# A change to a kernel

A Trainium2 kernel in raw Bass. Each change is traced through the code before it is run; then its result is given, and at the end why.

## The inputs

From the reference program:

~~~python
D_MODEL = 1024
BATCH = 1
SEQ = 512
DEPTH = 1
HEAD_DIM = 128
MIX_WIDTH = D_MODEL
GDN_WIDTH = MIX_WIDTH // 2
RET_WIDTH = MIX_WIDTH - GDN_WIDTH
GDN_HEADS = GDN_WIDTH // HEAD_DIM
RET_HEADS = RET_WIDTH // HEAD_DIM
SHORT_CONV = 4
FFN_CONV = 3
D_FF = ((8 * D_MODEL // 3 + 255) // 256) * 256
CHUNK = 64
RET_ROPE_BASE = 10000.0
EPS = 1e-6
IN_SPLITS = (GDN_WIDTH, GDN_WIDTH, GDN_WIDTH, GDN_WIDTH, GDN_HEADS, GDN_HEADS,
             RET_WIDTH, RET_WIDTH, RET_WIDTH, RET_WIDTH)
IN_COLS = 4 * GDN_WIDTH + 2 * GDN_HEADS + 4 * RET_WIDTH
DEPTH_2 = 2
HEAD_DIM_2 = 64
Q_HEADS = 8
KV_HEADS = 2
GROUP = Q_HEADS // KV_HEADS
ATTN_WIDTH = Q_HEADS * HEAD_DIM_2
KV_WIDTH = KV_HEADS * HEAD_DIM_2
WINDOW = 128
BLOCK = 128
POOL_WIDTH = D_MODEL - ATTN_WIDTH
POOL_WINDOWS = (2, 4, 8, 16)
POOL_GROUPS = len(POOL_WINDOWS)
POOL_GC = POOL_WIDTH // POOL_GROUPS
EVEN_IN = ATTN_WIDTH + 2 * KV_WIDTH + ATTN_WIDTH + POOL_WIDTH + POOL_WIDTH
CONV_WIDTH = D_MODEL
CONV_K = 31
def setup_inputs(seed=0):
    out = dict(first_inputs(seed))
    for name, value in second_inputs(seed + 1).items():
        if name != "x":
            out[name + "_2"] = value
    return out
def setup_inputs(seed=0):
    import zlib
    import numpy as np
    out = dict(_drawn_inputs(seed))
    spreads = {}
    factors = {'gdn_norm_w': 4.504, 'mlp_norm_w': 2.939, 'a_sinks_2': 3.802, 'c_ln_b_2': 4.766}
    for name, (base, spread) in spreads.items():
        noise = np.random.default_rng([zlib.crc32(name.encode()), seed]).standard_normal(out[name].shape)
        drawn = base * np.exp(spread * noise) if base else spread * noise
        out[name] = __import__('jax').numpy.asarray(drawn.astype(out[name].dtype))
    for name, factor in factors.items():
        out[name] = (out[name] * factor).astype(out[name].dtype)
    return out
~~~

## The kernel

This version passes the check below. Parts that the changes do not touch are left out, as marked.

~~~python
import math
from contextlib import ExitStack
import numpy as np
import concourse.bass as bass
from concourse import mybir
P = 128
S = 512
D = 1024
KT = D // P
NB = S // P
H = 4
GW = H * P
# ... lines 13 to 16 left out
LN_EXP_SET = 6
# ... lines 18 to 28 left out
MUL, ADD, SUB = ALU.mult, ALU.add, ALU.subtract
# ... lines 30 to 37 left out
U1, U2, U3, U4, U5, U6, U7, U8 = 0, 32, 40, 84, 108, 126, 134, 158
UNITS = 166
M1, M2, M3, M4, M5, M6, M7, M8 = 0, 32, 40, 84, 92, 110, 118, 142
PAIRS = UNITS // 2
FILL = {1: 0, 2: 1, 3: 2, 5: 3, 6: 4, 7: 5, 8: 6}
PE_TAPS = [4, 5, 5, 5, 5, 5, 6, 6]
REST_BANK = [4, 5, 7, 6]
# ... lines 45 to 50 stand in the diff
        if 0 <= n - 2 * q < 8:
            return q + (n - 2 * q) % 4, (n - 2 * q) // 4
    return n // 2, n % 2
def halves_when_done(u):
# ... lines 55 to 63 left out
def split_when_free(p):
    return 4 * p - 2 if 2 * (p - 2) in QUADS else 4 * (p - 1)
def loads_before(p):
    n = 0
# ... lines 68 to 75 stand in the diff
        base = (nc.sbuf_base + 31) // 32 * 32
        def at(name, shape, dt, off):
            return nc.alloc_sbuf_tensor_at(name, shape, dt, offset=base + off)
        def sem(name):
            return ctx.enter_context(nc.semaphore(name))
# ... lines 81 to 85 left out
        G = 204800
        IDENT = at("ident", [P, P], F32, G)
        ONES = at("ones", [P, P], F32, G + 512)
        RSTD = at("rstd", [P, S], F32, G + 1024)
        ACC = at("acc", [P, S], F32, G + 3072)
# ... lines 91 to 95 left out
        CB = at("const_bias", [P, 4], F32, G + 7232)
# ... lines 97 to 100 left out
        XTOK = at("x_tok", [P, NB, D], F32, AR + 32768)
# ... lines 102 to 138 left out
        BETA = SM[:, 3, :]
# ... lines 140 to 170 left out
        AS = at("att_small", [P, 8, 8], F32, A3 + 82368)
# ... lines 172 to 177 left out
        CV = at("conv", [P, KT, S], F32, A3 + 17344)
        GT3 = at("gate3", [P, KT, S], F32, A3 + 57344)
        DG = at("tap_diag", [P, sum(PE_TAPS), P], F32, AR + 16384)
        ABUF = at("a_buf", [P, 4, S], F32, A3 + 41920)
        CT = at("c_t", [P, 2, S], F32, A3 + 50112)
        REST = at("x_by_token", [P, NB, D], F32, A3)
        YTOK = at("y_by_token", [P, NB, D], F32, A3 + 57344)
# ... lines 185 to 190 stand in the diff
        bank_free = sem("bank_free")
        op_src, op_hi, op_lo = sem("op_src"), sem("op_hi"), sem("op_lo")
        sq_ready, acc_done = sem("sq_ready"), sem("acc_done")
        stat_filled, rstd_ready = sem("stat_filled"), sem("rstd_ready")
# ... lines 195 to 228 left out
        pt_filled, pt_ready = sem("pt_filled"), sem("pt_ready")
        ov_filled, ov_taken = sem("att_o_filled"), sem("att_o_taken")
        pool_ready, py_filled, py_taken = sem("pooled_ready"), sem("pool_y_filled"), sem("pool_y_taken")
        ff_prod, ff_hi, ff_lo = sem("ff_product"), sem("ff_hi"), sem("ff_lo")
# ... lines 233 to 241 stand in the diff
        rest_filled, rest_taken, ot_ready = sem("x_t_filled"), sem("x_t_taken"), sem("out_ready")
        block = ctx.enter_context(nc.Block())
        def f32(ap):
            return ap.bitcast(F32)
# ... lines 246 to 249 left out
        def _(sp):
# ... lines 251 to 326 left out
            with sp.Fori(0, 2) as i:
                for j in range(6):
                    sp.wait_ge(w_lo, i * 24 + 4 * (U4 // 2 + j - 1))
                    g = j % 3
                    pair(0, j % 2, w_down, i * 512 + 256 * (j // 3), r0=g * D, n=8 if g < 2 else 6)
# ... lines 332 to 361 left out
            for p in range(U7 // 2, U7 // 2 + 8):
# ... lines 363 to 368 left out
                if j == 2:
                    sp.wait_ge(op_src, 40)
                    sp.dma_start(WPOST[:, :], a["post_norm_2"][1:2, :].broadcast_to([P, D])) \
                        .then_inc(wpost_in, 16)
            for p in range(U7 // 2 + 8, U8 // 2):
                free_slot(p)
                pair(p, p % 2, w7, 2 * D + (p - U7 // 2 - 8) * 256)
            w8 = a["c_w_out_2"][0]
            for p in range(U8 // 2, PAIRS):
                free_slot(p)
                j = p - U8 // 2
# ... lines 380 to 406 left out
        def _(gp):
            def split_lo(n, later=0):
                gp.wait_ge(w_hi, later + n + 1)
                nc.gpsimd.tensor_tensor(ring_half(WL, n), raw_half(n), f32(ring_half(WH, n)), SUB) \
# ... lines 411 to 417 left out
            nc.gpsimd.memset(ONES[:, :], 1.0).then_inc(ones_ready, 1)
            nc.gpsimd.memset(CB[:, 0:1], EPS).then_inc(ones_ready, 1)
            nc.gpsimd.memset(CB[:, 1:2], math.log(P ** -0.5)).then_inc(ones_ready, 1)
            nc.gpsimd.memset(CB[:, 2:3], 1.0).then_inc(ones_ready, 1)
# ... lines 422 to 424 left out
            gp.wait_ge(gb_ready, 1)
            gp.wait_ge(c2_in, 96)
# ... lines 427 to 430 left out
            gp.wait_ge(dexp, 1)
# ... lines 432 to 434 left out
            gp.wait_ge(m_ready, 1)
# ... lines 436 to 439 left out
            for level in range(5):
                unit(19 + level)
                for c in range(NB):
                    gp.wait_ge(txp_filled, 4 * level + c + 1)
# ... lines 444 to 446 left out
            with gp.Fori(0, 11) as i:
                for j in range(8):
                    split_lo(2 * U3 + j, i * 8)
            def add_squares(st, k0, k1):
                if k0 == 0:
                    gp.wait_ge(rstd_ready, st)
                for k in range(k0, k1):
                    gp.wait_ge(sq_ready, 8 * st + k + 1)
                    if k == 0:
                        nc.gpsimd.tensor_copy(ACC[:, :], SQ3[:, 0, :]).then_inc(acc_done, 1)
                    else:
                        gp.wait_ge(acc_done, 8 * st + k)
                        nc.gpsimd.tensor_tensor(ACC[:, :], ACC[:, :], SQ3[:, k % 2, :], ADD) \
                            .then_inc(acc_done, 1)
            for u in range(U4, UNITS):
                for q, st in ((U5, 3), (U7, 5)):
                    if u == q + 1:
                        add_squares(st, 0, SPLIT_AT[0])
                    if u == q + 2:
                        add_squares(st, SPLIT_AT[1], SPLIT_AT[2])
                split_lo(2 * u)
                for q, st in ((U5, 3), (U7, 5)):
                    if u == q + 1:
                        add_squares(st, SPLIT_AT[0], SPLIT_AT[1])
                    if u == q + 2:
                        add_squares(st, SPLIT_AT[2], KT)
                n = u - 2 - U7
                if 0 <= n < 24:
                    if n == 0:
                        gp.wait_ge(rstd_ready, 6)
                    gp.wait_ge(bank_free, M7 + n + 1)
# ... lines 478 to 483 stand in the diff
                        gp.wait_ge(half_done, 2 * U7)
                        gp.wait_ge(par_ready, 4)
                    n0, n1 = sum(PE_TAPS[:k]), sum(PE_TAPS[:k + 1])
                    nc.gpsimd.tensor_tensor(DG[:, n0:n1, :],
# ... lines 488 to 491 left out
        def _(act):
            steps = [0]
            def table(n):
                nc.scalar.add_instruction(mybir.InstLoadActFuncSet(
                    name=nc.get_next_instruction_name(), act_func_set_id=n,
                    engine=mybir.EngineType.Activation, ins=[], outs=[]))
            def step(ins):
                steps[0] += 1
                ins.then_inc(achain, 1)
                act.wait_ge(achain, steps[0])
            def split_hi(n, i=None):
# ... lines 503 to 512 left out
                nc.scalar.activation(ring_half(WH, n), raw_half(n), ACT.Copy).then_inc(w_hi, 1)
            def splits(u):
                if u not in QUADS:
                    split_hi(2 * u + 3)
                if u not in QUADS and u + 1 not in QUADS:
                    split_hi(2 * u + 4)
            def operand_hi(src, dst, scale):
# ... lines 520 to 538 stand in the diff
            for k in range(KT):
                act.wait_ge(op_src, k + 1)
                operand_hi(XT[:, k, :], XA[:, k, 0, :], vec("attn_norm_w", k))
                square(0, k, XT[:, k, :], SC[:, 2 + k % 2, :])
                if k % 2 == 1 and k < 7:
# ... lines 544 to 548 left out
            def values(c):
                act.wait_ge(tok_filled, 2 * c + 2)
                for h in range(H):
                    nc.scalar.activation(VB[:, h, :], PS[:, 5, h * P:(h + 1) * P], ACT.Copy,
                                         scale=BETA[:, 4 * c + h:4 * c + h + 1]).then_inc(tokv_ready, 1)
            def new_values(c):
                act.wait_ge(u_filled, c + 1)
                nc.scalar.activation(UU[:, :, :], PS[:, 7, :].rearrange("p (h v) -> p h v", h=H), ACT.Copy) \
                    .then_inc(u_ready, 1)
            def outputs(c):
                act.wait_ge(so_filled, 2 * c + 1)
                nc.scalar.activation(KQ[:, :, 1, c * P:(c + 1) * P],
                                     PS[:, 6, :].rearrange("p (h i) -> p h i", h=H), ACT.Copy) \
                    .then_inc(o_ready, 1)
            def weights_t(c):
                act.wait_ge(nw_filled, c)
                nc.scalar.activation(NW[:, :, :], PS[:, 6, :].rearrange("p (h c) -> p h c", h=H), ACT.Copy) \
                    .then_inc(nw_ready, 1)
            def ret_out(h):
                act.wait_ge(ro_filled, h + 1)
                nc.scalar.activation(RV[:, h, :, :].rearrange("p b i -> p (b i)"), PS[:, 6, :], ACT.Copy) \
                    .then_inc(ro_ready, 1)
            def ret_norm(r):
                table(LN_EXP_SET)
                act.wait_ge(rssq_filled, r + 1)
                rr = RR[:, 2 * r:2 * r + 2, :]
                step(nc.scalar.activation(rr, MX[:, 0:2, :], ACT.Ln, bias=CB[:, 0:1], scale=1.0 / P))
                nc.scalar.activation(rr, rr, ACT.Exp, scale=-0.5).then_inc(rr_ready, 1)
# ... lines 577 to 579 left out
            for u in range(U1, U2):
                splits(u)
                if u == 0:
                    stat(0)
                if 1 <= u <= 12:
                    tile_silu(u - 1)
                if u == 12:
                    act.wait_ge(silu_done, 8)
                    nc.scalar.activation(SQ4[:, :, :], KQ[:, :, 0, :], ACT.Square).then_inc(sqk, 1)
                    table(LN_EXP_SET)
                    act.wait_ge(sp_in, 1)
                    step(nc.scalar.activation(SPM, SPM, ACT.Exp))
                    step(nc.scalar.activation(SPM, SPM, ACT.Ln, bias=CB[:, 2:3]))
                    step(nc.scalar.activation(ALD[:, 0:4], ALD[:, 0:4], ACT.Exp))
                    nc.scalar.activation(SPB, SPB, ACT.Exp, scale=-1.0).then_inc(sp_done, 1)
                    act.wait_ge(ssq_filled, 1)
                    step(nc.scalar.activation(R4[:, :, :], MX, ACT.Ln, bias=CB[:, 0:1]))
                    nc.scalar.activation(R4[:, :, :], R4[:, :, :], ACT.Exp, scale=-0.5).then_inc(r4_ready, 1)
                    nc.scalar.activation(SQ4[:, :, :], KQ[:, :, 1, :], ACT.Square).then_inc(sqk, 1)
                if u == 13:
                    act.wait_ge(ssq_filled, 2)
                    act.wait_ge(kq_normed, 1)
                    step(nc.scalar.activation(R4[:, :, :], MX, ACT.Ln, bias=CB[:, 0:1]))
                    nc.scalar.activation(R4[:, :, :], R4[:, :, :], ACT.Exp, scale=-0.5, bias=CB[:, 1:2]) \
                        .then_inc(r4_ready, 1)
                if u == 14:
                    act.wait_ge(gc_ready, 1)
                    nc.scalar.activation(EGC, GC, ACT.Exp).then_inc(eb_ready, 1)
                    act.wait_ge(gcb_filled, 1)
                    nc.scalar.activation(EB[:, :, :].rearrange("p a i -> p (a i)"),
                                         MX.rearrange("p b s -> p (b s)"), ACT.Exp).then_inc(eb_ready, 1)
                    act.wait_ge(dmm_ready, 1)
                    nc.scalar.activation(T[:, :, :], T[:, :, :], ACT.Exp).then_inc(dexp, 1)
                    act.wait_ge(dmm_ready, 2)
                    nc.scalar.activation(M[:, :, :], M[:, :, :], ACT.Exp, scale=-1.0).then_inc(dexp, 1)
                if u == 17:
                    act.wait_ge(tt_filled, 1)
                    nc.scalar.activation(TT[:, :, :].rearrange("p a i -> p (a i)"),
                                         MX.rearrange("p b s -> p (b s)"), ACT.Copy).then_inc(tt_ready, 1)
# ... lines 619 to 622 left out
                if u == 25:
                    act.wait_ge(ro_ready, 4)
                    nc.scalar.activation(RR[:, :, :], RV[:, :, :, :].rearrange("p h b i -> p h (b i)"),
                                         ACT.Square).then_inc(rsq_ready, 1)
# ... lines 627 to 646 left out
                if u == 31:
# ... lines 648 to 657 left out
                    nc.scalar.activation(RR[:, :, :], KQ[:, :, 1, :], ACT.Square).then_inc(rsq_ready, 1)
# ... lines 659 to 665 left out
            nc.scalar.activation(RR[:, :, :], RR[:, :, :], ACT.Exp, scale=-0.5).then_inc(rr_ready, 1)
# ... lines 667 to 682 left out
            with act.Fori(0, 11) as i:
                for j in range(4):
# ... lines 685 to 689 left out
                    else:
                        act.wait_ge(ff_prod, i * 2 + j - 1)
                        nc.scalar.activation(ACTS[:, bass.ds(i * 2 + (j - 2), 1), 0, :]
                                             .rearrange("p a s -> p (a s)"), PRODF[:, j - 2, :], ACT.Copy) \
                            .then_inc(ff_hi, 1)
            for u in range(U4, U5 + 1):
                if u > U4 and (u - U4) % 6 == 0:
                    for k in (2 * ((u - U4) // 6) - 2, 2 * ((u - U4) // 6) - 1):
                        act.wait_ge(bank_free, M4 + k + 1)
                        square(2, k, RES[:, k, :], SQ4B[:, k % 2, :])
                if u < U5:
                    splits(u)
            stat(2)
            for k in range(KT):
# ... lines 704 to 707 left out
                square(3, k, RES[:, k, :], SQ3[:, k % 2, :])
            def probs(j):
                act.wait_ge(sc_ready, j + 1)
                lo = P if j < 2 else 0
                for t in range(4):
                    nc.scalar.activation(SB[:, j % 2, t, lo:256], SB[:, j % 2, t, lo:256], ACT.Exp,
                                         bias=AS[:, 1, t:t + 1], accum_out=AS[:, 2, t:t + 1]) \
                        .then_inc(p_exp, 1)
                nc.scalar.activation(AS[:, 3, 0:4], AS[:, 3, 0:4], ACT.Exp).then_inc(p_exp, 1)
            for u in range(U5, U6):
                splits(u)
                if u == U5:
                    stat(3)
                j = u - (U5 + 6)
                if j == 0:
                    act.wait_ge(vt_filled, 1)
                    nc.scalar.activation(VS[:, :, :], PS[:, 7, :].rearrange("p (b d) -> p b d", b=NB),
                                         ACT.Copy).then_inc(vt_ready, 1)
                if 1 <= j <= 8:
                    act.wait_ge(pt_filled, j)
                    lo = 1 if j - 1 < 2 else 0
                    nc.scalar.activation(PTS[:, :, lo:2, :],
                                         PS[:, 6:8, :].rearrange("p b (t w i) -> p (b t) w i", t=2, w=2)
                                         [:, :, lo:2, :], ACT.Copy).then_inc(pt_ready, 1)
                if 0 <= j < 8:
                    probs(j)
                if 1 <= j <= 8:
                    b, kv = (j - 1) // 2, (j - 1) % 2
                    act.wait_ge(ov_filled, j)
                    nc.scalar.activation(MIXF[kv * HD2:(kv + 1) * HD2, 0:4, b * P:(b + 1) * P],
                                         PS[kv * HD2:(kv + 1) * HD2, 6, :]
                                         .rearrange("p (t i) -> p t i", t=4), ACT.Copy).then_inc(ov_taken, 1)
                if j == 9:
                    act.wait_ge(py_filled, 1)
                    for g in range(4):
                        nc.scalar.activation(PL[:, g, :], MX[:, g, :], ACT.Copy,
                                             scale=vec("pool_scale", g)).then_inc(py_taken, 1)
# ... lines 745 to 762 left out
            for u in range(U6, U7):
                splits(u)
                k = u - U6
                if k >= 1:
                    act.wait_ge(bank_free, M6 + k)
                    square(4, k - 1, Y[:, k - 1, :], SQ3[:, (k - 1) % 2, :])
            act.wait_ge(bank_free, M6 + KT)
            square(4, KT - 1, Y[:, KT - 1, :], SQ3[:, 1, :])
            stat(4)
            for k in range(KT):
# ... lines 773 to 776 left out
                square(5, k, RES[:, k, :], SQ3[:, k % 2, :])
            stat(5)
            def activate(n):
# ... lines 780 to 782 left out
                if n < 16:
                    t = ABUF[:, n % 4, :]
# ... lines 785 to 787 left out
            for u in range(U7, U8):
# ... lines 789 to 791 left out
                    activate(n - 1)
                if 4 <= n < 16:
                    act.wait_ge(glu_ready, n // 2 - 1)
                act.wait_ge(half_done, halves_when_done(u))
                nc.scalar.activation(ABUF[:, n % 4, :] if n < 16 else GT3[:, n - 16, :],
# ... lines 797 to 806 stand in the diff
                    nc.scalar.activation(CV[:, k, :], CV[:, k, :], ACT.Silu, bias=vec("ln_b", k)) \
                        .then_inc(ln_done, 1)
                if k >= 1:
                    act.wait_ge(op_src, 40 + k)
                    operand_hi(CV[:, k - 1, :], XB[:, k - 1, 0, :], 1.0)
                if k >= 3:
                    split_hi(2 * U8 + k + 1)
            def x_by_token(k):
                act.wait_ge(rest_filled, k + 1)
                nc.scalar.activation(REST[:, :, k * P:(k + 1) * P],
                                     PS[:, REST_BANK[k % 4], :].rearrange("p (b f) -> p b f", b=NB),
                                     ACT.Copy).then_inc(rest_taken, 1)
            def squares_by_token(g):
                for b in range(NB):
                    if b < NB - 1:
                        act.wait_ge(y_done, 3 * g + b + 1)
                    else:
                        act.wait_ge(half_done, 2 * U8 + 8 * (g + 1))
                    if 4 * g + b >= 2:
                        act.wait_ge(ysq_done, 4 * g + b - 1)
                    nc.scalar.activation(CT[:, b % 2, :], PS[:, (M8 + b) % 4, :], ACT.Square,
                                         accum_out=AS[:, 0, 4 * g + b:4 * g + b + 1]).then_inc(ysq_done, 1)
            for k in range(4):
                x_by_token(k)
                if k % 2 == 1:
                    split_hi(2 * U8 + 10 + k // 2)
            squares_by_token(0)
            for k in range(4):
                split_hi(2 * U8 + 12 + k)
# ... lines 836 to 838 left out
            nc.scalar.activation(AS[:, 2, 0:4], AS[:, 1, 0:4], ACT.Sqrt, bias=CB[:, 0:1], scale=1.0 / D) \
                .then_inc(ysd_ready, 1)
        @block.vector
        def _(dve):
# ... lines 843 to 845 left out
            def step(ins):
                steps[0] += 1
                ins.then_inc(dchain, 1)
                dve.wait_ge(dchain, steps[0] if late[0] is None else late[0] + steps[0])
            def tile_done(u):
                dve.wait_ge(half_done, halves_when_done(u))
            def operand_lo(f, src, dst_lo, dst_hi, scale=1.0):
                dve.wait_ge(op_hi, f + 1)
# ... lines 854 to 861 stand in the diff
                    dve.wait_ge(acc_done, n)
                    v.tensor_tensor(ACC[:, :], ACC[:, :], sq, ADD).then_inc(acc_done, 1)
            MX16 = MX.rearrange("p b (h i) -> p (b h) i", h=H)
            def lastdim(ap):
# ... lines 866 to 883 left out
            def conv_tile(u):
# ... lines 885 to 887 left out
                v.tensor_tensor(x[:, 3:3 + S], PS[:, u % 4, :], RSTD[:, :], MUL).then_inc(bank_free, 1)
                dve.wait_ge(bank_free, u + 1)
                step(v.tensor_scalar(d, x[:, 3:3 + S], GCW[:, 3, t:t + 1], None, MUL))
                for i in (2, 1):
                    step(v.scalar_tensor_tensor(out=d, in0=x[:, i:i + S], scalar=GCW[:, i, t:t + 1],
                                                in1=d, op0=MUL, op1=ADD))
                v.scalar_tensor_tensor(out=d, in0=x[:, 0:S], scalar=GCW[:, 0, t:t + 1], in1=d,
                                       op0=MUL, op1=ADD).then_inc(conv_ready, 1)
            SWAP = [i ^ 1 for i in range(32)]
            def rotate_tile(u):
# ... lines 898 to 905 left out
                v.tensor_tensor(d, d, SC[:, u % 2, :], ADD).then_inc(rot_ready, 1)
            def level(l):
# ... lines 908 to 917 left out
                for c in range(NB):
                    dve.wait_ge(txp_filled, 4 * l + c + 1)
                    u_ = half(TT[:, 4 * c:4 * c + 4, :], 1)
                    ins = v.tensor_tensor(u_, u_, part(4 + c, 256), SUB)
                    if l < 5:
                        t_ = half(T[:, 4 * c:4 * c + 4, :], 0)
                        ins = v.tensor_tensor(t_, t_, part(4 + c, 0), SUB)
# ... lines 925 to 943 left out
            def state(c):
                dve.wait_ge(so_filled, 2 * c + 2)
                for h in range(H):
# ... lines 947 to 949 left out
                    else:
                        ins = v.scalar_tensor_tensor(out=ST8[:, h, :], in0=ST8[:, h, :],
                                                     scalar=EB[:, 4 * c + h, P - 1:P], in1=ps,
                                                     op0=MUL, op1=ADD)
                ins.then_inc(s_ready, 1)
            for u in range(U1, U2):
                if u == 8:
                    dve.wait_ge(x_kept, 16)
                if u == 3:
                    tile_done(u)
                    dve.wait_ge(ab_filled, 1)
                    v.tensor_tensor(AB[:, :], PS[0:8, 7, :], RSTD[0:8, :], MUL).then_inc(ab_rows, 1)
# ... lines 962 to 990 left out
                if u == 14:
# ... lines 992 to 994 left out
                    v.tensor_tensor(TT[:, :, :], MX16, lastdim(GC), SUB).then_inc(x1_ready, 1)
# ... lines 996 to 1001 left out
                if u == 16:
# ... lines 1003 to 1009 left out
                    v.scalar_tensor_tensor(out=T[:, :, :], in0=T[:, :, :], scalar=-1.0,
                                           in1=IDENT[:, :].unsqueeze(1).broadcast_to([P, 16, P]),
                                           op0=MUL, op1=ADD).then_inc(t2_ready, 1)
# ... lines 1013 to 1020 left out
                if u == 0:
                    dve.wait_ge(rstd_ready, 1)
# ... lines 1023 to 1035 left out
                else:
                    v.tensor_tensor(GT[:, u - 24, :], PS[:, u % 4, :], RSTD[:, :], MUL).then_inc(bank_free, 1)
                if u == 1:
# ... lines 1039 to 1041 left out
                    v.tensor_tensor(ABL[:, :, :], ABR[:, :, :], f32(ABH[:, :, :]), SUB).then_inc(ab_split, 1)
# ... lines 1043 to 1079 left out
            dve.wait_ge(rstd_ready, 2)
            base_steps = steps[0]
            PER = 10
            with dve.Fori(0, 11) as i:
                late[0] = i * PER
                for j in range(4):
# ... lines 1086 to 1090 left out
                    v.tensor_tensor(x[:, 3:3 + S], PS[:, j, :], RSTD[:, :], MUL).then_inc(bank_free, 1)
# ... lines 1092 to 1103 left out
                for j in range(2):
# ... lines 1105 to 1107 left out
                    v.tensor_tensor(act_lo, PRODF[:, j, :], f32(act_hi), SUB).then_inc(ff_lo, 1)
# ... lines 1109 to 1111 left out
            for k in range(KT):
                tile_done(U4 + 6 * (k // 2) + 4 + k % 2)
                v.tensor_tensor(RES[:, k, :], PS[:, (M4 + k) % 4, :], RES[:, k, :], ADD).then_inc(bank_free, 1)
# ... lines 1115 to 1117 left out
            dve.wait_ge(rstd_ready, 3)
            for k in range(KT + 1):
                if k < KT:
                    v.scalar_tensor_tensor(out=RES[:, k, :], in0=RES[:, k, :], scalar=vec("final_norm_w", k),
                                           in1=RSTD[:, :], op0=MUL, op1=MUL).then_inc(op_src, 1)
# ... lines 1123 to 1145 left out
            def pool(g):
                src = UPD[:, 0, :]
                for i in range(g + 1):
                    dst = UPD[:, 1 + i % 2, :]
                    sh = 1 << i
                    step(v.tensor_tensor(dst[:, 16:], src[:, 16:], src[:, 16 - sh:16 + S - sh], ADD))
                    src = dst
                step(v.scalar_tensor_tensor(out=PL[:, g, :], in0=src[:, 16:], scalar=0.5 ** (g + 1),
                                            in1=UPD[:, 0, 16:], op0=MUL, op1=SUB))
                step(v.tensor_tensor(src[:, 16:32], src[:, 16:32], ITAB[:, g, :], MUL))
                v.tensor_tensor(PL[:, g, 0:16], src[:, 16:32], UPD[:, 0, 16:32], SUB).then_inc(pool_ready, 1)
            dve.wait_ge(ali_in, 64)
            for u in range(U5, U6):
# ... lines 1159 to 1163 left out
                if n == 0:
                    dve.wait_ge(rstd_ready, 4)
# ... lines 1166 to 1168 left out
                v.tensor_tensor(dst, bank, RSTD[:, :], MUL).then_inc(bank_free, 1)
# ... lines 1170 to 1186 left out
            def post(st, name, f, yt):
                dve.wait_ge(rstd_ready, st + 1)
                first = steps[0]
                for k in range(KT + 2):
                    if k < KT:
                        v.scalar_tensor_tensor(out=yt[:, k % 2, :], in0=Y[:, k, :], scalar=vec(name, k),
                                               in1=RSTD[:, :], op0=MUL, op1=MUL).then_inc(dchain, 1)
                        steps[0] += 1
                    if 1 <= k <= KT:
                        dve.wait_ge(dchain, first + k)
                        v.tensor_tensor(RES[:, k - 1, :], RES[:, k - 1, :], yt[:, (k - 1) % 2, :], ADD) \
# ... lines 1198 to 1215 left out
            def taps(n, tiles):
                for _ in range(n):
# ... lines 1218 to 1223 left out
                    d = (CV[:, k, :], CT[:, k % 2, :])[chain]
                    if i <= own + 1 and (i > 1 or k > 0):
                        dve.wait_ge(dchain, last_of_chain[chain] if i <= own else max(last_of_chain))
                    if i == own + 1:
                        v.tensor_tensor(CV[:, k, :], CV[:, k, :], CT[:, k % 2, :], ADD).then_inc(cv_ready, 1)
                        continue
                    if i == own:
                        dve.wait_ge(cv_filled, k + 1)
                        ins = v.tensor_tensor(d, d, PS[:, 4 + k % 3, :], ADD)
                    elif i == 0:
                        ins = v.tensor_scalar(d, GLU[:, k, i:i + S], DCW[:, i, k:k + 1], vec("dw_b", k), MUL, ADD)
                    elif i == 1:
                        ins = v.tensor_scalar(d, GLU[:, k, i:i + S], DCW[:, i, k:k + 1], None, MUL)
                    else:
                        ins = v.scalar_tensor_tensor(out=d, in0=GLU[:, k, i:i + S], scalar=DCW[:, i, k:k + 1],
                                                     in1=d, op0=MUL, op1=ADD)
# ... lines 1240 to 1242 left out
            for k in range(KT):
                dve.wait_ge(scaled, 2 * k + 2)
                dve.wait_ge(sig_done, k + 1)
                v.tensor_tensor(GLU[:, k, CK - 1:], ABUF[:, 2 * k % 4, :], ABUF[:, (2 * k + 1) % 4, :], MUL) \
                    .then_inc(glu_ready, 1)
                dve.wait_ge(glu_ready, k + 1)
# ... lines 1249 to 1262 stand in the diff
                    dve.wait_ge(ln_done, k)
                    v.tensor_tensor(CV[:, k - 1, :], CV[:, k - 1, :], GT3[:, k - 1, :], MUL) \
                        .then_inc(op_src, 1)
                if k >= 2:
                    operand_lo(48 + k - 2, CV[:, k - 2, :], XB[:, k - 2, 1, :], XB[:, k - 2, 0, :])
# ... lines 1268 to 1274 left out
            v.tensor_tensor(AS[:, 1, 0:4], AS[:, 0, 0:4], AS[:, 0, 4:8], ADD).then_inc(yss_ready, 1)
# ... lines 1276 to 1279 left out
            for b in range(NB):
                for g in range(2):
                    y = YTOK[:, b, g * 512:(g + 1) * 512]
                    v.scalar_tensor_tensor(out=y, in0=y, scalar=AS[:, 3, b:b + 1],
                                           in1=REST[:, b, g * 512:(g + 1) * 512],
                                           op0=MUL, op1=ADD).then_inc(ot_ready, 1)
        @block.tensor
        def _(pe):
            mm, tr = nc.tensor.matmul, nc.tensor.transpose
# ... lines 1289 to 1291 left out
            def three(out, w_hi_, w_lo_, x_hi_, x_lo_, first, last):
                mm(out, w_hi_, x_hi_, start=first, stop=False)
                mm(out, w_hi_, x_lo_, start=False, stop=False)
                return mm(out, w_lo_, x_hi_, start=False, stop=last)
# ... lines 1296 to 1305 left out
            def deltanet_ssq():
# ... lines 1307 to 1310 left out
                for h in range(H):
                    ins = mm(PS[:, 4 + h, :], ONES[:, :], RR[:, h, :], start=True, stop=True)
                ins.then_inc(rssq_filled, 1)
            def unit(u, m, X, fill=None, later=None, mlater=None, midway=None):
                for q in QUADS:
                    if 0 <= u - q < 4:
                        if u == q:
# ... lines 1318 to 1323 left out
                            if midway is not None:
                                stat(midway)
# ... lines 1326 to 1333 left out
            def wide_half(n, X, fill=None, last_of=None):
                q0 = max(q for q in WIDE if q <= n // 2)
                k = n - 2 * q0
                m = q0 if q0 < U2 else M8 + q0 - U8
# ... lines 1338 to 1342 left out
                for b in range(NB):
                    if k == 0:
                        pe.wait_ge(bank_free, m + b - 3)
                    xh, xl = (X[:, k, q, b * P:(b + 1) * P] for q in range(2))
                    ins = three(PS[:, (m + b) % 4, :], xh, xl, w, wl, k == 0, k == KT - 1)
                    if k == KT - 1 and b < NB - 1 and last_of is not None:
# ... lines 1349 to 1355 stand in the diff
                for b in range(NB):
                    ins = mm(PS[:, 6, b:b + 1], RSTD[0:1, b * P:(b + 1) * P], ONES[0:1, 0:1],
                             start=True, stop=True)
                return ins
# ... lines 1360 to 1376 left out
            def ret_head(h):
# ... lines 1378 to 1383 left out
                def score(jb):
                    if 4 * h + jb >= 2:
                        pe.wait_ge(rs_ready, 4 * h + jb - 1)
                    mm(PS[:, 4 + jb % 2, 0:S - jb * P], RK[:, h % 2, jb * P:(jb + 1) * P],
                       RQ[:, h % 2, jb * P:], start=True, stop=True).then_inc(rs_filled, 1)
                def value(jb):
                    pe.wait_ge(rs_ready, 4 * h + jb + 1)
                    ins = mm(PS[:, 6, jb * P:], RV[:, h, jb, :], RS[:, jb % 2, 0:S - jb * P],
# ... lines 1392 to 1399 left out
            def level(l):
# ... lines 1401 to 1403 left out
                for c in range(NB):
# ... lines 1405 to 1409 left out
                    for h in range(H):
                        a_ = 4 * c + h
                        ins = mm(PS[:, 4 + c, h * 64:(h + 1) * 64], M[:, a_, :], half(TT[:, a_, :], 1),
                                 start=True, stop=True)
                    ins.then_inc(xp_filled, 1)
                for c in range(NB):
                    pe.wait_ge(xs_ready, 4 * l + c + 1)
                    pe.wait_ge(xz_ready, 4 * l + c + 1)
                    for h in range(H):
                        a_ = 4 * c + h
                        ins = mm(PS[:, 4 + c, 256 + h * 64:256 + (h + 1) * 64], T[:, a_, :],
                                 half(XZ[:, c, h, :], 1), start=True, stop=True)
                        if l < 5:
                            ins = mm(PS[:, 4 + c, h * 64:(h + 1) * 64], XZ[:, c, h, :],
# ... lines 1424 to 1434 left out
            def weights_t(c):
                pe.wait_ge(tokk_ready, c + 1)
                pe.wait_ge(o_ready, c)
                for h in range(H):
                    ins = mm(PS[:, 6, h * P:(h + 1) * P], KB[:, h, :], TT[:, 4 * c + h, :], start=True, stop=True)
                ins.then_inc(nw_filled, 1)
            def new_values(c):
# ... lines 1442 to 1445 left out
                for h in range(H):
                    o = PS[:, 7, h * P:(h + 1) * P]
                    ins = mm(o, TT[:, 4 * c + h, :], VB[:, h, :], start=True, stop=(c == 0))
                    if c >= 1:
                        ins = mm(o, NW[:, h, :], ST8[:, h, :], start=False, stop=True)
                ins.then_inc(u_filled, 1)
            def out_and_state(c):
# ... lines 1453 to 1458 left out
                for h in range(H):
                    o = PS[:, 6, h * P:(h + 1) * P]
                    ins = mm(o, UU[:, h, :], QKT[:, 4 * c + h, :], start=True, stop=(c == 0))
# ... lines 1462 to 1477 left out
            for u in range(U1, U2):
# ... lines 1479 to 1485 left out
                if u == 3:
                    pe.wait_ge(ab_split, 2)
                    pe.wait_ge(rstd_ready, 1)
# ... lines 1489 to 1498 left out
                if u == 12 or u == 13:
# ... lines 1500 to 1502 left out
                    if u == 13:
                        pe.wait_ge(r4_ready, 1)
                        pe.wait_ge(gu_ready, 1)
                        mm(PS[:, 4, 0:16], UPPER, GG, start=True, stop=True).then_inc(gc_filled, 1)
# ... lines 1507 to 1574 left out
            stat(1)
# ... lines 1576 to 1594 left out
            stat(2)
# ... lines 1596 to 1606 left out
            def scores(j):
# ... lines 1608 to 1611 left out
                for t in range(4):
                    lo = 0 if b else P
                    ins = mm(PS[:, 4 + t // 2, (t % 2) * 256 + lo:(t % 2 + 1) * 256],
# ... lines 1615 to 1617 left out
            def values(j):
# ... lines 1619 to 1621 left out
                for w in range(0 if b else 1, 2):
                    ins = mm(PS[r, 6, :], VS[:, b - 1 + w, r], PTS[:, :, w, :],
                             start=(w == (0 if b else 1)), stop=(w == 1))
                ins.then_inc(ov_filled, 1)
            for u in range(U5, U6):
# ... lines 1627 to 1629 left out
                if j == 0:
                    pe.wait_ge(bank_free, M5 + 6)
                    pe.wait_ge(rstd_ready, 4)
# ... lines 1633 to 1641 left out
                if j == 9:
# ... lines 1643 to 1645 left out
                    for g in range(4):
                        ins = mm(PS[:, 4 + g, :], PW[:, g, :], PL[:, g, :], start=True, stop=True)
# ... lines 1648 to 1651 left out
            stat(4)
            def conv_part(k):
                pe.wait_ge(glu_ready, k + 1)
                pe.wait_ge(diag_ready, k + 1)
                if k >= 3:
                    pe.wait_ge(cv_ready, k - 2)
                else:
                    pe.wait_ge(py_taken, 4)
                n = PE_TAPS[k]
                for t in range(n):
                    i = CK - n + t
# ... lines 1663 to 1682 stand in the diff
                for b in range(NB):
# ... lines 1684 to 1693 stand in the diff
                    wide_half(2 * (U8 + 4 * g) + k, XB, fill=6 if g == 0 else None, last_of=y_done)
                if g == 0:
                    for k in range(4, KT):
                        x_by_token(k)
# ... lines 1698 to 1728 left out
def kernel(**inputs):
# ... lines 1730 to 1740 left out
    out = nc.dram_tensor("result", (1, S, D), F32, kind="ExternalOutput").ap()
# ... lines 1742 to 1745 left out
~~~

## The check

Each version is built for the chip and then run in the instruction-level simulator with its race detector on. The run must end, and the outputs must be finite and agree with the reference within bounds. A version can fail by a data race, a semaphore race, a deadlock, NaN or inf, wrong values, a read of memory that it has not written, or a refusal by the build. The simulator fills memory that was never written with NaN and refuses most reads of bytes that still belong to an earlier tile.

## Change 1, to the kernel above

~~~diff
--- before.py
+++ after.py
@@ -45,6 +45,7 @@
 RET_GAP = [19, 20, 23, 24]
 QUADS = (U2, U5, U6, U7)
 SPLIT_AT = [3, 5, 7]
+SHIFTED_BY_DVE = 3
 WIDE = (12, U8, U8 + 4)
 def unit_half(n):
     for q in QUADS:
@@ -68,8 +69,6 @@
     for q in range(p % 2, p + 1, 2):
         n += 3 if U6 <= 2 * q < U7 else 2
     return n
-def acc_round(st):
-    return st - (st > 6)
 def build(nc, a, const, out, x_t):
     ctx = ExitStack()
     with ctx:
@@ -185,6 +184,8 @@
         WPOST = at("post_w", [P, D], F32, A3 + 75776)
         PS = ctx.enter_context(nc.psum_tensor("ps", [P, 8, S], F32))
         MX = PS[:, 4:8, :]
+        MEAN = ABUF[:, 0, :]
+        OFF = ABUF[:, 3, :]
         raw_in = [sem("raw_in0"), sem("raw_in1")]
         w_hi, w_lo = sem("w_hi_ready"), sem("w_lo_ready")
         half_done = sem("half_done")
@@ -233,9 +234,11 @@
         sig_done = sem("sigmoid_done")
         diag_ready, glu_ready = sem("tap_diag_ready"), sem("glu_ready")
         cv_filled, cv_ready = sem("conv_part_filled"), sem("conv_ready")
+        mean_ready, off_ready, var_ready = sem("mean_ready"), sem("mean_off_ready"), sem("var_ready")
+        centered, centered_last, shifted = sem("ln_centered"), sem("ln_centered_last"), sem("ln_shifted")
         ln_added, scaled = sem("ln_square_added"), sem("layer7_scaled")
         ln_in, ln_done = sem("ln_in"), sem("ln_silu")
-        cm_filled, cm_taken = sem("mean_filled"), sem("mean_taken")
+        cm_filled = sem("mean_filled")
         vt_filled, vt_ready = sem("att_v_filled"), sem("att_v_ready")
         wpost_in, y_done, ysq_done = sem("post_w_in"), sem("y_block_done"), sem("y_squared")
         yss_ready, ysd_ready = sem("y_sum_ready"), sem("y_deviation_ready")
@@ -478,6 +481,16 @@
                     t = ABUF[:, n % 4, :] if n < 16 else GT3[:, n - 16, :]
                     nc.gpsimd.tensor_tensor(t, t, RSTD[:, :], MUL).then_inc(scaled, 1)
                 split_lo(2 * u + 1)
+                if u == U8 + 1:
+                    gp.wait_ge(mean_ready, 1)
+                    for k in range(KT - 1):
+                        nc.gpsimd.tensor_tensor(CV[:, k, :], CV[:, k, :], MEAN, SUB).then_inc(centered, 1)
+                    gp.wait_ge(off_ready, 1)
+                    gp.wait_ge(centered, KT - 1)
+                    gp.wait_ge(centered_last, 1)
+                    gp.wait_ge(ln_added, KT)
+                    for k in range(SHIFTED_BY_DVE, KT):
+                        nc.gpsimd.tensor_tensor(CV[:, k, :], CV[:, k, :], OFF, SUB).then_inc(shifted, 1)
                 k = u - U7 - 2
                 if 0 <= k < KT:
                     if k == 0:
@@ -520,19 +533,12 @@
                 nc.scalar.activation(dst, src, ACT.Copy, scale=scale).then_inc(op_hi, 1)
             def square(st, k, src, dst):
                 if k >= 2:
-                    if st == 6:
-                        act.wait_ge(ln_added, k - 1)
-                    else:
-                        act.wait_ge(acc_done, 8 * acc_round(st) + k - 1)
+                    act.wait_ge(acc_done, 8 * st + k - 1)
                 nc.scalar.activation(dst, src, ACT.Square).then_inc(sq_ready, 1)
             def stat(st):
                 table(LN_EXP_SET)
-                if st == 6:
-                    act.wait_ge(ln_added, KT)
-                else:
-                    act.wait_ge(stat_filled, acc_round(st) + 1)
-                step(nc.scalar.activation(RSTD[:, :], PS[:, 6 if st == 6 else 7, :], ACT.Ln,
-                                          bias=CB[:, 0:1], scale=1.0 / D))
+                act.wait_ge(stat_filled, st + 1)
+                step(nc.scalar.activation(RSTD[:, :], PS[:, 7, :], ACT.Ln, bias=CB[:, 0:1], scale=1.0 / D))
                 nc.scalar.activation(RSTD[:, :], RSTD[:, :], ACT.Exp, scale=-0.5).then_inc(rstd_ready, 1)
             act.wait_ge(par_ready, 1)
             act.wait_ge(ones_ready, 5)
@@ -797,10 +803,21 @@
                                      PS[:, (M7 + n) % 4, :], ACT.Copy).then_inc(bank_free, 1)
             split_hi(2 * U8 + 3)
             activate(23)
+            act.wait_ge(glu_ready, KT)
+            act.wait_ge(cm_filled, 1)
+            nc.scalar.activation(MEAN, PS[:, 7, :], ACT.Copy, scale=1.0 / (P * (KT - 1))).then_inc(mean_ready, 1)
             for k in range(KT):
-                act.wait_ge(cm_taken, k + 1)
-                square(6, k, CV[:, k, :], CT[:, k % 2, :])
-            stat(6)
+                if k < KT - 1:
+                    act.wait_ge(centered, k + 1)
+                else:
+                    act.wait_ge(centered_last, 1)
+                if k >= 2:
+                    act.wait_ge(ln_added, k - 1)
+                nc.scalar.activation(ABUF[:, 1 + k % 2, :], CV[:, k, :], ACT.Square).then_inc(sq_ready, 1)
+            table(LN_EXP_SET)
+            act.wait_ge(var_ready, 1)
+            step(nc.scalar.activation(RSTD[:, :], ACC[:, :], ACT.Ln, bias=CB[:, 0:1]))
+            nc.scalar.activation(RSTD[:, :], RSTD[:, :], ACT.Exp, scale=-0.5).then_inc(rstd_ready, 1)
             for k in range(KT + 1):
                 if k < KT:
                     act.wait_ge(ln_in, k + 1)
@@ -854,8 +871,8 @@
                 v.scalar_tensor_tensor(out=dst_lo, in0=src, scalar=scale, in1=f32(dst_hi), op0=MUL, op1=SUB) \
                     .then_inc(op_lo, 1)
             def accumulate(st, k, sq):
-                n = 8 * acc_round(st) + k
-                dve.wait_ge(sq_ready, 8 * st + k + 1)
+                n = 8 * st + k
+                dve.wait_ge(sq_ready, n + 1)
                 if k == 0:
                     v.tensor_copy(ACC[:, :], sq).then_inc(acc_done, 1)
                 else:
@@ -1249,14 +1266,26 @@
                 taps(19, k + 1)
             taps(CK * KT, KT)
             dve.wait_ge(cv_ready, KT)
-            dve.wait_ge(cm_filled, 1)
-            for k in range(KT):
-                v.scalar_tensor_tensor(out=CV[:, k, :], in0=PS[:, 7, :], scalar=-1.0 / D, in1=CV[:, k, :],
-                                       op0=MUL, op1=ADD).then_inc(cm_taken, 1)
+            dve.wait_ge(mean_ready, 1)
+            v.tensor_tensor(CV[:, KT - 1, :], CV[:, KT - 1, :], MEAN, SUB).then_inc(centered_last, 1)
+            dve.wait_ge(cm_filled, 2)
+            v.scalar_tensor_tensor(out=OFF, in0=PS[:, 7, :], scalar=1.0 / D, in1=MEAN, op0=MUL, op1=SUB) \
+                .then_inc(off_ready, 1)
+            dve.wait_ge(off_ready, 1)
+            step(v.tensor_tensor(ACC[:, :], OFF, OFF, MUL))
+            dve.wait_ge(ln_added, KT)
+            step(v.scalar_tensor_tensor(out=ACC[:, :], in0=PS[:, 6, :], scalar=1.0 / D, in1=ACC[:, :],
+                                        op0=MUL, op1=SUB))
+            v.tensor_scalar(ACC[:, :], ACC[:, :], 0.0, None, ALU.max).then_inc(var_ready, 1)
+            dve.wait_ge(centered, KT - 1)
+            for k in range(SHIFTED_BY_DVE):
+                step(v.tensor_tensor(CV[:, k, :], CV[:, k, :], OFF, SUB))
             dve.wait_ge(rstd_ready, 7)
             dve.wait_ge(gate_done, 16 - 1)
             for k in range(KT + 2):
                 if k < KT:
+                    if k >= SHIFTED_BY_DVE:
+                        dve.wait_ge(shifted, k + 1 - SHIFTED_BY_DVE)
                     v.scalar_tensor_tensor(out=CV[:, k, :], in0=CV[:, k, :], scalar=vec("ln_g", k),
                                            in1=RSTD[:, :], op0=MUL, op1=MUL).then_inc(ln_in, 1)
                 if 1 <= k <= KT:
@@ -1349,7 +1378,7 @@
                         ins.then_inc(last_of, 1)
                 ins.then_inc(half_done, 1)
             def stat(st):
-                pe.wait_ge(acc_done, 8 * (acc_round(st) + 1))
+                pe.wait_ge(acc_done, 8 * (st + 1))
                 mm(PS[:, 7, :], ONES[:, :], ACC[:, :], start=True, stop=True).then_inc(stat_filled, 1)
             def rstd_columns(n):
                 pe.wait_ge(rstd_ready, n)
@@ -1663,20 +1692,30 @@
                     ins = mm(PS[:, 4 + k % 3, :], DG[:, sum(PE_TAPS[:k]) + t, :], GLU[:, k, i:i + S],
                              start=(t == 0), stop=(t == n - 1))
                 ins.then_inc(cv_filled, 1)
+            def channel_sum(k):
+                pe.wait_ge(cv_ready, k + 1)
+                if k == 0:
+                    pe.wait_ge(rstd_ready, 6)
+                if k == KT - 1:
+                    pe.wait_ge(mean_ready, 1)
+                ins = mm(PS[:, 7, :], ONES[:, :], CV[:, k, :], start=(k == 0), stop=(k >= KT - 2))
+                if k >= KT - 2:
+                    ins.then_inc(cm_filled, 1)
+            sum_after = {9: 0, 12: 1, 14: 2, 17: 3, 20: 4, 23: 5}
             conv_after = {2 * k + 4: k for k in range(KT)}
             for n in range(24):
                 unit(U7 + n, M7 + n, XA, fill=5 if n == 0 else None, midway=5)
                 if n in conv_after:
                     conv_part(conv_after[n])
-            pe.wait_ge(rstd_ready, 6)
+                if n in sum_after:
+                    channel_sum(sum_after[n])
+            channel_sum(KT - 2)
             for k in range(KT):
-                pe.wait_ge(cv_ready, k + 1)
-                ins = mm(PS[:, 7, :], ONES[:, :], CV[:, k, :], start=(k == 0), stop=(k == KT - 1))
-            ins.then_inc(cm_filled, 1)
-            for k in range(KT):
+                if k == KT - 1:
+                    channel_sum(k)
                 pe.wait_ge(sq_ready, 48 + k + 1)
-                ins = mm(PS[:, 6, :], ONES[:, :], CT[:, k % 2, :], start=(k == 0), stop=(k == KT - 1))
-                ins.then_inc(ln_added, 1)
+                mm(PS[:, 6, :], ONES[:, :], ABUF[:, 1 + k % 2, :], start=(k == 0), stop=(k == KT - 1)) \
+                    .then_inc(ln_added, 1)
             def x_by_token(k):
                 if k >= 4:
                     pe.wait_ge(rest_taken, k - 3)
@@ -1684,10 +1723,10 @@
                     ins = tr(PS[:, REST_BANK[k % 4], b * P:(b + 1) * P], RES[:, k, b * P:(b + 1) * P],
                              IDENT[:, :])
                 ins.then_inc(rest_filled, 1)
-            pe.wait_ge(cm_taken, KT)
+            pe.wait_ge(off_ready, 1)
             for k in range(3):
                 x_by_token(k)
-            pe.wait_ge(rstd_ready, 7)
+            pe.wait_ge(var_ready, 1)
             x_by_token(3)
             for g in range(2):
                 for k in range(KT):
~~~

### Trace

1. The hunks, in order.
   - `SHIFTED_BY_DVE = 3` is new, and `acc_round` goes.
   - `MEAN` and `OFF` are new names for `ABUF[:, 0, :]` and `ABUF[:, 3, :]`.
   - Semaphores `mean_ready`, `off_ready`, `var_ready`, `centered`, `centered_last` and `shifted` are added; `cm_taken` is removed.
   - GpSimd, at u = U8+1: seven subtractions of `MEAN` from CV tiles 0..6, later five subtractions of `OFF` from tiles 3..7.
   - Scalar: `square` and `stat` lose their st == 6 arm. `MEAN` is copied from bank 7, squares go to ABUF 1 and 2, and RSTD is built from ACC.
   - Vector: `accumulate` is renumbered. CV tile 7 is centred, `OFF` and the variance are formed, tiles 0..2 are shifted, and the norm loop waits on `shifted`.
   - Tensor: `stat` is renumbered. `channel_sum` is spread through the unit loop on bank 7, square sums on bank 6 read ABUF 1 and 2, and two waits before `x_by_token` change.

2. Renumbering. For st = 0..5, `acc_round(st)` equalled st, so `8 * st + k` is the same number. Stage 6 now has its own code: `sq_ready` still runs from 48 to 56, and PE waits for `48 + k + 1`. `rstd_ready` still reaches 7 once, from the new Exp. The counts agree.

3. Who owns ABUF when `MEAN` is written? The last readers are the GLU products, tile k reading slots `2 * k % 4` and `(2 * k + 1) % 4`. Scalar has `act.wait_ge(glu_ready, KT)` before writing slot 0, and the squares into slots 1 and 2 follow it. `OFF` (slot 3) is written by Vector, which issued those GLU products and has waited on `glu_ready`. The reuse is ordered.

4. Bank 7. `channel_sum(0)` waits for `rstd_ready` 6, so the stage 5 statistic has been read before `start=True`. The conv parts use banks `4 + k % 3`, that is 4, 5 and 6, so bank 7 holds the running sum. k = 6 stops and raises `cm_filled` to 1; Scalar reads the bank and raises `mean_ready`. k = 7 waits for `mean_ready` before adding with start=False. The Trainium skill's PSUM page says that a write without `first_mm` adds where the bits are set and that `last_mm` has no observable effect, so accumulation continues to `cm_filled` = 2. Vector reads the bank after `cm_filled` 2, and bank 7 is reused at `x_by_token(2)` only after `off_ready`. No conflict here.

5. Bank 6. Its last conv user is k = 5. PE reaches the square sums after `channel_sum(6)`, which needs `cv_ready` 7, and Vector has taken bank 6 before `cv_ready` 6. Vector reads the sums after `ln_added` 8, and `x_by_token(3)` writes bank 6 only after `var_ready`, which follows that read. Ordered.

6. Can the waits form a cycle? GpSimd enters its block after `split_lo(2 * U8 + 3)`; the matching `split_hi(2 * U8 + 3)` is issued by Scalar before `MEAN`. `centered` then runs 1..7. Scalar's square 0 needs `centered` 1, square 2 needs `ln_added` 1, and square 6 needs `centered` 7 and `ln_added` 5. PE's sum 0 needs `sq_ready` 49, and sum 6 needs 55. Then PE runs `channel_sum(7)`, raising `cm_filled` to 2, and waits for 56, whose square needs `centered_last`. Vector raises that after `mean_ready`, before its wait for `cm_filled` 2. `ln_added` reaches 8, then `var_ready`. GpSimd's later waits (`off_ready`, `ln_added` 8) are met too. No cycle appears in the printed lines.

7. Readers of each CV tile before its in-place change. Tiles 0..6: GpSimd writes them after `mean_ready` 1, which follows `cm_filled` 1, which follows the PE sums of k = 0..6 in PE program order. The PE reads of those tiles are finished.

8. Tile 7 needs the same test. Is the PE read in `channel_sum(7)` finished before Vector overwrites it? Vector has:
   `dve.wait_ge(cv_ready, KT)`
   `dve.wait_ge(mean_ready, 1)`
   `v.tensor_tensor(CV[:, KT - 1, :], CV[:, KT - 1, :], MEAN, SUB).then_inc(centered_last, 1)`
   Only afterwards comes `dve.wait_ge(cm_filled, 2)`. `mean_ready` 1 covers PE work up to k = 6 only; in fact `channel_sum(7)` itself waits for `mean_ready` 1. So the write is not held until the read is over.

9. Is the order perhaps the other way, with the write before the read? PE's waits ahead of `channel_sum(7)` are `sq_ready` 55, `cv_ready` 8 and `mean_ready` 1.
   - `sq_ready` 55 comes from square 6, which waits for `centered` 7 (GpSimd) and `ln_added` 5 (PE). `centered_last` is waited on only for k = 7, whose increment is 56, and PE waits for 56 after the read.
   - `cv_ready` 8 is raised before the subtraction.
   - GpSimd's seven subtractions wait on `mean_ready` and on nothing from Vector's centring.
   No chain leads from `centered_last` to the PE read. The two accesses to `CV[:, 7, :]` are unordered both ways.

10. What the values would be. `OFF = PS7 / D - MEAN` requires raw sums of all eight tiles. On a likely timing Vector subtracts soon after `mean_ready`, while PE waits through seven squares, so PE sums an already centred tile 7. Then PS7 is short by 128 times `MEAN`, and `OFF` is off by one eighth of `MEAN`. This is a second consequence of the same fault, finite, and its size against the bound cannot be told from these lines.

11. The remaining places. In the shift, Vector handles tiles 0..2 after `centered` 7 and `ln_added` 8, so the squares have read them. GpSimd handles 3..7 after `centered`, `centered_last` and `ln_added` 8. Vector's norm loop waits for `shifted` from 1 at k = 3 to 5 at k = 7. ACC is written by Vector with chained steps and read by Scalar after `var_ready`. GpSimd touches only SBUF; the variance instruction has one PSUM input, within the PSUM page's limit of one. These close.

12. Forecast. The read of CV tile 7 by the matmul and Vector's in-place subtraction have no semaphore between them in either direction, on every schedule. A race detector is expected to report that pair before any value is compared; wrong values would be the next symptom.

Verdict before the run: it fails with a data race (chance of passing: 4 in 100).

### Result

The version failed with a data race.

~~~text
RaceCondition: Single-core race (core 0)
READ(conv_128) without proper synchronization with prior op WRITE(conv_128) which is DVE instruction #962, but this READ is only synchronized with DVE instructions through #961.
Prior Instruction I-4359 : DVE TensorTensor wait:S[mean_ready]>=1 out=[dt.float32@conv_128_set+3584:[[4096, 128], [1, 512]]] in=[dt.float32@conv_128_set+3584:[[4096, 128], [1, 512]], dt.float32@a_buf_131_set:[[2048, 128], [1, 512]]] op=AluOpType.subtract  update:S[ln_centered_last]++1
Current Instruction I-8693 :  PE Matmult wait:S[mean_ready]>=1 out=[dt.float32@ps_set+3584:[[4096, 128], [1, 512]]] in=[dt.float32@conv_128_set+3584:[[4096, 128], [1, 512]], dt.float32@ones_54_set:[[128, 128], [1, 128]]] start_tensor_calc=False stop_tensor_calc=True tile_size=(128, 128) tile_position=(0, 0)  update:S[mean_filled]++1
~~~

## Trying a fix

Steps 8 and 9 found this fault. DVE #962 (I-4359) is the centring of tile 7, at byte offset 3584 of conv_128; PE I-8693 is channel_sum(7). Both wait for mean_ready 1, and neither for the other. The raw sum must be read first, so the subtraction needs cm_filled 2.

~~~diff
--- before.py
+++ after.py
@@ -1268,6 +1268,6 @@
             dve.wait_ge(cv_ready, KT)
             dve.wait_ge(mean_ready, 1)
+            dve.wait_ge(cm_filled, 2)
             v.tensor_tensor(CV[:, KT - 1, :], CV[:, KT - 1, :], MEAN, SUB).then_inc(centered_last, 1)
-            dve.wait_ge(cm_filled, 2)
             v.scalar_tensor_tensor(out=OFF, in0=PS[:, 7, :], scalar=1.0 / D, in1=MEAN, op0=MUL, op1=SUB) \
                 .then_inc(off_ready, 1)
~~~

Completion of channel_sum(7) now precedes the overwrite, so both the race and the short sum close. The added wait makes no cycle: channel_sum(7) needs sq_ready 55, cv_ready 8 and mean_ready 1, none of which depends on centered_last, and sq_ready 56 is awaited only afterwards. No count changes. The remaining risk is a fault hidden behind the first, in an alias set by left-out lines or in the variance's accuracy; passing is likely. Chance of passing: 88 in 100.

The patched version stopped with an error in the simulator.

~~~text
RuntimeError: I-8693: start=False matmul into ps outside an open accumulation group in that PSUM bank (none started, already stopped, or the data belongs to another group): missing start=True?
~~~

### A second try, on top of the first

The first fault is gone, and one that it hid shows: I-8693 is again channel_sum(7). The change's stop=(k >= KT - 2) closes the bank 7 group at k = 6, while start=(k == 0) makes k = 7 a start=False matmul. The simulator refuses it as outside an open group; step 4 had argued from the bits alone that it may continue. A repair can use two legal groups. Two closed groups avoid resting on a read inside an open one. With start=True at k = 7, bank 7 holds only s7, the raw sum of tile 7. The first seven sum to 7 * P * MEAN, so the wanted (7 * P * MEAN + s7) / D - MEAN equals (s7 / P - MEAN) * P / D, which OFF must now compute.

~~~diff
--- before.py
+++ after.py
@@ -1270,6 +1270,6 @@
             dve.wait_ge(cm_filled, 2)
             v.tensor_tensor(CV[:, KT - 1, :], CV[:, KT - 1, :], MEAN, SUB).then_inc(centered_last, 1)
-            v.scalar_tensor_tensor(out=OFF, in0=PS[:, 7, :], scalar=1.0 / D, in1=MEAN, op0=MUL, op1=SUB) \
-                .then_inc(off_ready, 1)
+            step(v.scalar_tensor_tensor(out=OFF, in0=PS[:, 7, :], scalar=1.0 / P, in1=MEAN, op0=MUL, op1=SUB))
+            v.tensor_scalar(OFF, OFF, P / D, None, MUL).then_inc(off_ready, 1)
             dve.wait_ge(off_ready, 1)
             step(v.tensor_tensor(ACC[:, :], OFF, OFF, MUL))
@@ -1699,5 +1699,5 @@
                 if k == KT - 1:
                     pe.wait_ge(mean_ready, 1)
-                ins = mm(PS[:, 7, :], ONES[:, :], CV[:, k, :], start=(k == 0), stop=(k >= KT - 2))
+                ins = mm(PS[:, 7, :], ONES[:, :], CV[:, k, :], start=(k in (0, KT - 1)), stop=(k >= KT - 2))
                 if k >= KT - 2:
                     ins.then_inc(cm_filled, 1)
~~~

Both bank 7 groups now start and stop properly, and mean_ready orders Scalar's read before the second overwrites the bank. The two OFF operations are chained by step, and off_ready rises once, after the final value, so its waits keep their counts. The algebra gives the same offset from the raw tile 7 sum. The added dchain count goes through steps[0]. What remains is a later hidden fault or aliasing in left-out lines; passing is likely. Chance of passing: 88 in 100.

The patched version passed the check.

The pass confirms both patches in the simulator; nothing ran on a chip. The first cures the race: tile 7's centring now waits for `channel_sum(7)`. The second meets the simulator's group rule and computes the same offset from the sum of tile 7 and `MEAN`, with one more Vector instruction; it mends no fault that the flag rules of step 4 give a chip. "at byte offset 3584" is false: rows span 4096 elements, so 3584 is 7 * 512 elements.

## Why change 1 failed

The rule is that an in-place write must wait for the last read of the old bytes; the message's missing order between the two engines shows it broken. In the kernel before the change, `dve.wait_ge(cm_filled, 1)` stood before every centring, so PE had summed all eight tiles first.

The second rule comes from the simulator's refusal: in this kernel a matmul with start=False must fall in a group that is open in its bank. The old sum had one start and one stop, at k = 0 and k = 7.

A chip could be harmed by the race, depending on timing: the Trainium skill's architecture page calls unsynced concurrent access to the same memory a real hazard, and a raw sum and a centred sum give different `OFF` values (not run). By the flag rules that step 4 names, the early stop alone would not change a chip's sum (not run).

The trace in hindsight. The forecast was right about the data race, and steps 8 and 9 decided it. The report has the write as the prior instruction, the order that step 10 took as likely. Step 10's arithmetic recounts: 128 times MEAN over 1024 is one eighth of MEAN; the simulator stopped before comparing values, so that error is not run.

Step 4 judged bank 7 by the written-bits and found no conflict. It did not ask whether the simulator accepts a start=False matmul after a stop, and the next run showed that it does not. The race had hidden this second fault.

The passing run keeps the lines that steps 3, 5, 7 and 11 close. Of the waits that step 6 follows, the patched version moves one, so that `cm_filled` 2 now precedes `centered_last`; the run ended without a deadlock.

To carry over. When a reduction is split so that one engine centres a tile in place while another still has to sum it, check that a semaphore raised by one of those two accesses, or by a later compute instruction or drain of its engine, is awaited before the other, directly or through a chain of waits; a common earlier event awaited by both orders nothing between them. Where the sum itself is split, check too that each start=False matmul finds its group still open.
